# Slot count of the shared work pool `qpool` in a task-interleaved gMLP and SSD hybrid layer

A Trainium2 kernel in Tile, reviewed for correctness before it was run.

## The reference

~~~python
import jax, jax.numpy as jnp
from jax import lax
import numpy as np
D_MODEL = 1024
BATCH = 1
SEQ = 2048
DEPTH = 1
MIX_WIDTH = 2 * D_MODEL
CHUNK = 128
GMLP_WIDTH = MIX_WIDTH // 2
GMLP_HEADS = 8
GMLP_HEAD_DIM = GMLP_WIDTH // GMLP_HEADS
SSD_WIDTH = MIX_WIDTH - GMLP_WIDTH
SSD_HEAD_DIM = 64
SSD_HEADS = SSD_WIDTH // SSD_HEAD_DIM
SSD_GROUPS = 4
HEADS_PER_GROUP = SSD_HEADS // SSD_GROUPS
D_STATE = 128
CONV_WIDTH = 4
CONV_DIM = SSD_WIDTH + 2 * SSD_GROUPS * D_STATE
IN_COLS = 3 * GMLP_WIDTH + SSD_WIDTH + CONV_DIM + SSD_HEADS
SPLITS = (GMLP_WIDTH, 2 * GMLP_WIDTH, 3 * GMLP_WIDTH,
          3 * GMLP_WIDTH + SSD_WIDTH, 3 * GMLP_WIDTH + SSD_WIDTH + CONV_DIM)
EPS = 1e-6
DT_MIN = 1e-3
DT_MAX = 1e-1
kernel_name = "hymba_gmlp_ssd_hybrid"
def rms_norm(x, w):
    xf = x.astype(jnp.float32)
    y = xf * lax.rsqrt(jnp.mean(xf * xf, axis=-1, keepdims=True) + EPS)
    return (y * w.astype(jnp.float32)).astype(x.dtype)
def grouped_rms_norm(x, w, group_size):
    shp = x.shape
    xf = x.astype(jnp.float32).reshape(*shp[:-1], shp[-1] // group_size, group_size)
    y = xf * lax.rsqrt(jnp.mean(xf * xf, axis=-1, keepdims=True) + EPS)
    return (y.reshape(shp) * w.astype(jnp.float32)).astype(x.dtype)
def layer_norm(x, w, b):
    xf = x.astype(jnp.float32)
    mu = jnp.mean(xf, axis=-1, keepdims=True)
    xc = xf - mu
    y = xc * lax.rsqrt(jnp.mean(xc * xc, axis=-1, keepdims=True) + EPS)
    return (y * w.astype(jnp.float32) + b.astype(jnp.float32)).astype(x.dtype)
def causal_depthwise_conv(x, w, b):
    k, c = w.shape
    out = lax.conv_general_dilated(
        x, w[:, None, :].astype(x.dtype), window_strides=(1,), padding=[(k - 1, 0)],
        dimension_numbers=('NWC', 'WIO', 'NWC'), feature_group_count=c)
    return out + b.astype(x.dtype)
def spatial_gating(u, v, zg, v_norm_w, v_norm_b, ws, bs, out_norm_w):
    bsz, seq, _ = u.shape
    nc = seq // CHUNK
    vn = layer_norm(v, v_norm_w, v_norm_b).reshape(bsz, nc, CHUNK, GMLP_HEADS, GMLP_HEAD_DIM)
    causal = jnp.tril(jnp.ones((CHUNK, CHUNK), dtype=bool))
    ws_c = jnp.where(causal[None], ws, 0.0)
    s = jnp.einsum('hts,bcshd->bcthd', ws_c.astype(vn.dtype), vn) + bs.T[None, None, :, :, None]
    s = s.reshape(bsz, seq, GMLP_WIDTH)
    y = u * s * jax.nn.silu(zg)
    return grouped_rms_norm(y, out_norm_w, GMLP_HEAD_DIM)
def ssd_mixer(xbc, z, dt_raw, conv_w, conv_b, dt_bias, a_log, d_skip, norm_w):
    bsz, seq, _ = xbc.shape
    nc = seq // CHUNK
    f32 = jnp.float32
    xbc = jax.nn.silu(causal_depthwise_conv(xbc, conv_w, conv_b))
    xs, bm, cm = jnp.split(xbc, [SSD_WIDTH, SSD_WIDTH + SSD_GROUPS * D_STATE], axis=-1)
    xs = xs.astype(f32).reshape(bsz, nc, CHUNK, SSD_GROUPS, HEADS_PER_GROUP, SSD_HEAD_DIM)
    bm = bm.astype(f32).reshape(bsz, nc, CHUNK, SSD_GROUPS, D_STATE)
    cm = cm.astype(f32).reshape(bsz, nc, CHUNK, SSD_GROUPS, D_STATE)
    dt = jax.nn.softplus(dt_raw.astype(f32) + dt_bias.astype(f32))
    dt = dt.reshape(bsz, nc, CHUNK, SSD_GROUPS, HEADS_PER_GROUP)
    a = -jnp.exp(a_log.astype(f32)).reshape(SSD_GROUPS, HEADS_PER_GROUP)
    da_cs = jnp.cumsum(dt * a, axis=2)
    xdt = xs * dt[..., None]
    causal = jnp.tril(jnp.ones((CHUNK, CHUNK), dtype=bool))[None, None, :, :, None, None]
    seg = da_cs[:, :, :, None] - da_cs[:, :, None, :]
    decay = jnp.exp(jnp.where(causal, seg, -jnp.inf))
    cb = jnp.einsum('bclgn,bcsgn->bclsg', cm, bm)
    y_diag = jnp.einsum('bclsg,bclsgr,bcsgrp->bclgrp', cb, decay, xdt)
    decay_to_end = jnp.exp(da_cs[:, :, -1:] - da_cs)
    states = jnp.einsum('bclgn,bclgr,bclgrp->bcgrpn', bm, decay_to_end, xdt)
    chunk_decay = jnp.exp(da_cs[:, :, -1])
    def step(carry, inp):
        st, dec = inp
        return carry * dec[..., None, None] + st, carry
    init = jnp.zeros_like(states[:, 0])
    _, prev_states = lax.scan(step, init, (jnp.moveaxis(states, 1, 0), jnp.moveaxis(chunk_decay, 1, 0)))
    prev_states = jnp.moveaxis(prev_states, 0, 1)
    y_off = jnp.einsum('bclgn,bcgrpn,bclgr->bclgrp', cm, prev_states, jnp.exp(da_cs))
    d = d_skip.astype(f32).reshape(SSD_GROUPS, HEADS_PER_GROUP)[:, :, None]
    y = (y_diag + y_off + xs * d).reshape(bsz, seq, SSD_WIDTH).astype(z.dtype)
    return grouped_rms_norm(y * jax.nn.silu(z), norm_w, SSD_WIDTH // SSD_GROUPS)
def hybrid_layer(x, pre_w, w_in, v_norm_w, v_norm_b, ws, bs, gmlp_norm_w,
                 conv_w, conv_b, dt_bias, a_log, d_skip, ssd_norm_w, w_out, post_w):
    h = rms_norm(x, pre_w)
    proj = jnp.einsum('bld,dc->blc', h, w_in)
    u, v, zg, z, xbc, dt_raw = jnp.split(proj, SPLITS, axis=-1)
    y_a = spatial_gating(u, v, zg, v_norm_w, v_norm_b, ws, bs, gmlp_norm_w)
    y_b = ssd_mixer(xbc, z, dt_raw, conv_w, conv_b, dt_bias, a_log, d_skip, ssd_norm_w)
    mixed = jnp.einsum('blc,cd->bld', jnp.concatenate([y_a, y_b], axis=-1), w_out)
    return x + rms_norm(mixed, post_w)
def setup_inputs(seed: int = 0) -> dict:
    key = jax.random.key(seed)
    ks = jax.random.split(key, 18)
    nrm = jax.random.normal
    dt = jnp.exp(jax.random.uniform(ks[10], (DEPTH, SSD_HEADS)) * (np.log(DT_MAX) - np.log(DT_MIN)) + np.log(DT_MIN))
    return {
        "x": nrm(ks[0], (BATCH, SEQ, D_MODEL), jnp.float32),
        "pre_norm_w": 1.0 + 0.02 * nrm(ks[1], (DEPTH, D_MODEL)),
        "w_in": nrm(ks[2], (DEPTH, D_MODEL, IN_COLS)) * D_MODEL ** -0.5,
        "gmlp_v_norm_w": 1.0 + 0.02 * nrm(ks[3], (DEPTH, GMLP_WIDTH)),
        "gmlp_v_norm_b": 0.02 * nrm(ks[4], (DEPTH, GMLP_WIDTH)),
        "gmlp_ws": nrm(ks[5], (DEPTH, GMLP_HEADS, CHUNK, CHUNK)) * CHUNK ** -0.5,
        "gmlp_bs": 1.0 + 0.02 * nrm(ks[6], (DEPTH, GMLP_HEADS, CHUNK)),
        "gmlp_norm_w": 1.0 + 0.02 * nrm(ks[7], (DEPTH, GMLP_WIDTH)),
        "conv_w": nrm(ks[8], (DEPTH, CONV_WIDTH, CONV_DIM)) * CONV_WIDTH ** -0.5,
        "conv_b": 0.02 * nrm(ks[9], (DEPTH, CONV_DIM)),
        "dt_bias": dt + jnp.log(-jnp.expm1(-dt)),
        "a_log": jnp.log(jax.random.uniform(ks[11], (DEPTH, SSD_HEADS), minval=1.0, maxval=16.0)),
        "d_skip": 1.0 + 0.02 * nrm(ks[12], (DEPTH, SSD_HEADS)),
        "ssd_norm_w": 1.0 + 0.02 * nrm(ks[13], (DEPTH, SSD_WIDTH)),
        "w_out": nrm(ks[14], (DEPTH, MIX_WIDTH, D_MODEL)) * MIX_WIDTH ** -0.5,
        "post_norm_w": 1.0 + 0.02 * nrm(ks[15], (DEPTH, D_MODEL)),
    }
def reference(x, pre_norm_w, w_in, gmlp_v_norm_w, gmlp_v_norm_b, gmlp_ws, gmlp_bs, gmlp_norm_w,
              conv_w, conv_b, dt_bias, a_log, d_skip, ssd_norm_w, w_out, post_norm_w):
    h = x
    for i in range(DEPTH):
        h = hybrid_layer(h, pre_norm_w[i], w_in[i], gmlp_v_norm_w[i], gmlp_v_norm_b[i],
                         gmlp_ws[i], gmlp_bs[i], gmlp_norm_w[i], conv_w[i], conv_b[i],
                         dt_bias[i], a_log[i], d_skip[i], ssd_norm_w[i], w_out[i], post_norm_w[i])
    return h
_first_inputs = setup_inputs
def setup_inputs(seed=0):
    import zlib
    import numpy as np
    out = dict(_first_inputs(seed))
    spreads = {}
    factors = {'gmlp_v_norm_w': 8.0,
     'gmlp_v_norm_b': 8.0,
     'gmlp_bs': 8.0,
     'gmlp_norm_w': 5.762,
     'conv_b': 3.814,
     'd_skip': 8.0,
     'ssd_norm_w': 5.512,
     'post_norm_w': 4.049}
    for name, (base, spread) in spreads.items():
        noise = np.random.default_rng([zlib.crc32(name.encode()), seed]).standard_normal(out[name].shape)
        drawn = base * np.exp(spread * noise) if base else spread * noise
        out[name] = __import__('jax').numpy.asarray(drawn.astype(out[name].dtype))
    for name, factor in factors.items():
        out[name] = (out[name] * factor).astype(out[name].dtype)
    return out
_narrow_inputs = setup_inputs
def setup_inputs(seed=0):
    out = dict(_narrow_inputs(seed))
    wider = {'gmlp_v_norm_w': 8.88,
     'gmlp_v_norm_b': 8.59,
     'gmlp_bs': 9.19,
     'gmlp_norm_w': 4.62,
     'd_skip': 6.31,
     'ssd_norm_w': 4.68,
     'post_norm_w': 3.32}
    for name, times in wider.items():
        mean = out[name].mean()
        out[name] = (mean + times * (out[name] - mean)).astype(out[name].dtype)
    return out
_drawn_inputs = setup_inputs
def setup_inputs(seed=0):
    import zlib
    import numpy as np
    out = dict(_drawn_inputs(seed))
    spreads = {}
    factors = {}
    for name, (base, spread) in spreads.items():
        noise = np.random.default_rng([zlib.crc32(name.encode()), seed]).standard_normal(out[name].shape)
        drawn = base * np.exp(spread * noise) if base else spread * noise
        out[name] = __import__('jax').numpy.asarray(drawn.astype(out[name].dtype))
    for name, factor in factors.items():
        out[name] = (out[name] * factor).astype(out[name].dtype)
    return out
~~~

## The kernel before

This version deadlocked:

~~~text
DeadlockException: Deadlock detected!
Tile row_w_13309 (needed by I-13310, InstDMACopy from kernel.py::120) is waiting for a slot of tag 'row_w' (without tag= or offset=, a tile's tag is its name) of pool 'const' (bufs=1); all of that tag's slots are held by row_w_5541.
Tile st_ps_9138 (needed by I-9139, InstMatmult from kernel.py::369) is waiting for a slot of tag 'ps' of pool 'ps' (bufs=2); all of that tag's slots are held by s_ps_9098, y_ps_9132.
Tile v_9068 (needed by I-9069, InstDMACopy from kernel.py::424) is waiting for a slot of tag 'q' of pool 'qpool' (bufs=18); all of that tag's slots are held by v_8918, v_8922, v_9056, v_9060, v_9064, xde_9019, y_8676, y_8678, y_8702, y_8745, y_8747, y_8841, y_8945, y_8947, y_9009, y_9045, y_9047, zs_8853.
Tile a_9608 (needed by I-9609, InstActivation from kernel.py::136) is waiting for a slot of tag 'a' (without tag= or offset=, a tile's tag is its name) of pool 'apool' (bufs=3); all of that tag's slots are held by a_9429, a_9487, a_9562.
Tile acc_9738 (needed by I-9739, InstMatmult from kernel.py::140) is waiting for a slot of tag 'pj' of pool 'pj' (bufs=6); all of that tag's slots are held by acc_9437, acc_9456, acc_9463, acc_9478, acc_9708, acc_9731.
Tile b_9845 (needed by I-9846, InstActivation from kernel.py::136) is waiting for a slot of tag 'b' (without tag= or offset=, a tile's tag is its name) of pool 'bpool' (bufs=5); all of that tag's slots are held by b_9196, b_9292, b_9347, b_9434, b_9767.
[cut]
~~~

~~~python
from contextlib import ExitStack, nullcontext
import concourse.bass as bass
import concourse.tile as tile
from concourse import mybir
from concourse.masks import make_identity, make_upper_triangular
from concourse._compat import with_exitstack
F32 = mybir.dt.float32
F32R = mybir.dt.float32r
AF = mybir.ActivationFunctionType
ALU = mybir.AluOpType
PSUM = bass.MemoryType.PSUM
DRAM = bass.MemoryType.DRAM
P = 128
T = 512
NB = 4
NT = T // P
DM = 1024
KT = DM // P
NH = 16
NG = 4
HG = NH // NG
HD = 64
GC = HG * HD
WC = 512
EPS = 1e-6
RUN = 1.36
SPACE = 2.5
LOOK_A = 2
LOOK_B = 3
PAIRS = ((2, 0), (3, 1))
PRODS = {
    "M4": ([(1, 1, 1)], [(1, 1, 0), (-1, 0, 0)]),
    "M2": ([(1, 1, 0), (1, 1, 1)], [(1, 0, 0)]),
    "M5": ([(1, 0, 0), (1, 0, 1)], [(1, 1, 1)]),
    "M3": ([(1, 0, 0)], [(1, 0, 1), (-1, 1, 1)]),
    "M1": ([(1, 0, 0), (1, 1, 1)], [(1, 0, 0), (1, 1, 1)]),
    "M7": ([(1, 0, 1), (-1, 1, 1)], [(1, 1, 0), (1, 1, 1)]),
    "M6": ([(1, 1, 0), (-1, 0, 0)], [(1, 0, 0), (1, 0, 1)]),
}
SETS = (("M4", "M2"), ("M5", "M3"), ("M1", "M7"), ("M6",))
@with_exitstack
def hybrid_kernel(ctx: ExitStack, tc: tile.TileContext, x, x_t, pre_w, w_u, w_dt,
                  v_w, v_b, ws_t, bs_t, gn_w, conv_w, conv_b, dt_bias, a_log, d_skip, sn_w,
                  post_w, out):
    nc = tc.nc
    const = ctx.enter_context(tc.tile_pool(name="const", bufs=1))
    apool = ctx.enter_context(tc.tile_pool(name="apool", bufs=3))
    bpool = ctx.enter_context(tc.tile_pool(name="bpool", bufs=5))
    rpool = ctx.enter_context(tc.tile_pool(name="rpool", bufs=6))
    gpool = ctx.enter_context(tc.tile_pool(name="gpool", bufs=31))
    qpool = ctx.enter_context(tc.tile_pool(name="qpool", bufs=18))
    sm = ctx.enter_context(tc.tile_pool(name="sm", bufs=2))
    pj = ctx.enter_context(tc.tile_pool(name="pj", bufs=6, space=PSUM))
    ps = ctx.enter_context(tc.tile_pool(name="ps", bufs=2, space=PSUM))
    dram = ctx.enter_context(tc.tile_pool(name="dram", bufs=1, space=DRAM))
    def bank(name):
        return ps.tile([P, T], F32, name=name, tag="ps")
    def gfull(name):
        return gpool.tile([P, 3 + T], F32, name=name, tag="g")
    def gt(name):
        return gfull(name)[:, 0:T]
    def qt(name):
        return qpool.tile([P, GC], F32, name=name, tag="q")
    def rt(name):
        return rpool.tile([P, 2, T], F32, name=name, tag="r")
    hd = [[dram.tile([P, 2, T], F32, name=f"hd{b}_{j}") for j in range(4)] for b in range(NB)]
    ac = [{(m, j): dram.tile([P, 2, T], F32, name=f"ac{p}{m}{j}") for m in PRODS for j in range(2)
           if len(PRODS[m][0]) > 1} for p in range(2)]
    zs_d = [dram.tile([NT, P, DM], F32, name=f"zs{b}") for b in range(NB)]
    v_d = [dram.tile([NT, P, DM], F32, name=f"vd{b}") for b in range(NB)]
    raw_d = [[dram.tile([P, NB * T], F32, name=f"raw{g}_{i}") for i in range(4)] for g in range(NG)]
    y_d = [[dram.tile([P, 2, T], F32, name=f"yd{b}_{j}") for j in range(8)] for b in range(NB)]
    po_d = [[dram.tile([NT, P, WC], F32, name=f"po{b}_{n}") for n in range(2)] for b in range(NB)]
    ident = const.tile([P, P], F32, name="ident")
    make_identity(nc, ident)
    tri = const.tile([P, P], F32, name="tri")
    make_upper_triangular(nc, tri[:, :])
    ones = const.tile([P, P], F32, name="ones")
    nc.vector.memset(ones, 1.0)
    mhalf = const.tile([P, 8], F32, name="mhalf")
    nc.vector.memset(mhalf, -0.5)
    state = [const.tile([P, GC], F32, name=f"state{g % 2}") for g in range(2)]
    pre_c = const.tile([P, KT], F32, name="pre_c")
    y_c = const.tile([P, 16], F32, name="y_c")
    cw = const.tile([P, 16, 4], F32, name="cw")
    cb = const.tile([P, 16], F32, name="cb")
    hvec = const.tile([P, 3, NH], F32, name="hvec")
    na = const.tile([P, NH], F32, name="na")
    wdt = const.tile([P, KT, NH], F32, name="wdt")
    wsT = const.tile([P, 8, P], F32, name="wsT")
    SB = const.tile([P, 8, P], F32, name="SB")
    def setup():
        for i, v in enumerate((dt_bias, a_log, d_skip)):
            nc.sync.dma_start(out=hvec[:, i, :], in_=v.partition_broadcast(P))
        nc.scalar.activation(na, hvec[:, 1, :], AF.Exp)
        nc.vector.tensor_scalar(na, na, -1.0, None, ALU.mult)
        nc.sync.dma_start(out=cw, in_=conv_w)
        nc.sync.dma_start(out=cb, in_=conv_b)
        yield 60
        nc.sync.dma_start(out=y_c[:, 0:8], in_=gn_w)
        nc.sync.dma_start(out=y_c[:, 8:16], in_=sn_w)
        nc.sync.dma_start(out=wsT, in_=ws_t)
        nc.sync.dma_start(out=SB, in_=v_b.partition_broadcast(P).rearrange("p (h d) -> p h d", h=8))
        bsT = sm.tile([P, 8], F32, name="bsT", bufs=1)
        nc.sync.dma_start(out=bsT, in_=bs_t)
        yield 20
        nc.gpsimd.tensor_tensor(wsT, wsT, tri[:, :].unsqueeze(1).broadcast_to([P, 8, P]), ALU.mult)
        yield 30
        rs_ps = bank("rs_ps")
        for h in range(8):
            nc.tensor.matmul(rs_ps[:, h * 2:h * 2 + 2], lhsT=wsT[:, h, :], rhs=ones[:, 0:2], start=True, stop=True)
        rsum = sm.tile([P, 16], F32, name="rsum", bufs=1)
        nc.vector.tensor_copy(rsum, rs_ps[:, 0:16])
        for h in range(8):
            nc.vector.tensor_scalar(SB[:, h, :], SB[:, h, :], rsum[:, 2 * h:2 * h + 1], bsT[:, h:h + 1],
                                    ALU.mult, ALU.add)
    row_w = {}
    def row_weights(src):
        t = const.tile([P, DM], F32, name="row_w")
        nc.sync.dma_start(out=t, in_=src.partition_broadcast(P))
        return t
    turn = [0]
    def two_input_engine():
        turn[0] += 1
        return nc.gpsimd if turn[0] % 3 == 0 else nc.vector
    def operand(pool, name, terms, keep=None):
        first = rt("r0")
        nc.sync.dma_start(out=first, in_=terms[0][1])
        if len(terms) > 1:
            second = rt("r1")
            nc.sync.dma_start(out=second, in_=terms[1][1])
            two_input_engine().tensor_tensor(first, first, second, ALU.add if terms[1][0] > 0 else ALU.subtract)
            if keep is not None:
                nc.sync.dma_start(out=keep, in_=first)
        w = pool.tile([P, 2, 2, T], F32R, name=name)
        nc.scalar.activation(w[:, :, 0, :], first, AF.Copy)
        two_input_engine().tensor_tensor(w[:, :, 1, :], first, w[:, :, 0, :], ALU.subtract)
        return w
    def mm3(dst, a_hi, a_lo, b_hi, b_lo, first, last):
        nc.tensor.matmul(dst, lhsT=a_hi, rhs=b_hi, start=first, stop=False, skip_group_check=True)
        nc.tensor.matmul(dst, lhsT=a_hi, rhs=b_lo, start=False, stop=False, skip_group_check=True)
        return nc.tensor.matmul(dst, lhsT=a_lo, rhs=b_hi, start=False, stop=last, skip_group_check=True)
    def rsqrt_mean(ss, n, inv, name):
        ms = sm.tile([P, n], F32, name=name + "_ms")
        nc.vector.tensor_scalar(ms, ss, inv, EPS, ALU.mult, ALU.add)
        r = sm.tile([P, n], F32, name=name + "_r")
        nc.gpsimd.tensor_tensor(r, ms, mhalf[:, 0:n], ALU.pow)
        return r
    def rsqrt_mean2(ss, n, inv, name):
        tot = sm.tile([P, n], F32, name=name + "_tot")
        nc.vector.tensor_tensor(tot, ss[:, :, 0], ss[:, :, 1], ALU.add)
        return rsqrt_mean(tot, n, inv, name)
    junk = const.tile([P, WC], mybir.dt.bfloat16, name="junk")
    def sumsq(dst, src, n):
        nc.scalar.activation(junk[:, 0:n], src, AF.Square, accum_out=dst)
    tasks = []
    now = [0.0]
    last = [-9.0]
    step_end = []
    def advance(task):
        with tc.issue_after(step_end[0]) if step_end else nullcontext():
            d = next(task[1], None)
        if d is None:
            tasks.remove(task)
        else:
            task[0] = now[0] + d
    def spawn(gen, delay=0):
        task = [now[0] + delay, gen]
        tasks.append(task)
        if delay == 0:
            advance(task)
        return task
    def run_out(task):
        while task in tasks:
            advance(task)
    def run_tasks():
        due = [t for t in tasks if t[0] <= now[0]]
        if due and now[0] >= last[0] + SPACE:
            last[0] = now[0]
            advance(min(due, key=lambda t: t[0]))
    def load_x(b):
        for c in range(NT):
            for n in range(2):
                xt = gt("xt")
                nc.sync.dma_start(out=xt, in_=x[(b * NT + c) * P:(b * NT + c + 1) * P, n * WC:(n + 1) * WC])
                yield c, n, xt
    def prep(b):
        ss = sm.tile([P, NT, 2], F32, name="x_ss")
        dg = gt("dg").rearrange("p (c n) -> p c n", c=NT)
        for c, n, xt in load_x(b):
            sumsq(ss[:, c, n:n + 1], xt, WC)
        r = rsqrt_mean2(ss, NT, 1.0 / DM, "x")
        nc.vector.tensor_tensor(dg, ident[:, :].unsqueeze(1).broadcast_to([P, NT, P]),
                                r[:, :].unsqueeze(2).broadcast_to([P, NT, P]), ALU.mult)
        if b:
            yield 0
        rp = bank("r_ps")
        nc.tensor.matmul(rp, lhsT=ones, rhs=dg.rearrange("p c n -> p (c n)"), start=True, stop=True)
        rb = gt("rb")
        nc.vector.tensor_copy(rb, rp)
        dtp = bank("dt_ps")
        for j in range(4):
            h = rt("h")
            nc.sync.dma_start(out=h, in_=x_t[b, j])
            for kk in range(2):
                k = 2 * j + kk
                nc.vector.scalar_tensor_tensor(h[:, kk, :], h[:, kk, :], pre_c[:, k:k + 1], rb, ALU.mult, ALU.mult)
            nc.sync.dma_start(out=hd[b][j], in_=h)
            for kk in range(2):
                k = 2 * j + kk
                for c in range(NT):
                    nc.tensor.matmul(dtp[:, c * NH:(c + 1) * NH], lhsT=h[:, kk, c * P:(c + 1) * P], rhs=wdt[:, k, :],
                                     start=k == 0 and c == 0, stop=k == KT - 1 and c == NT - 1, skip_group_check=True)
            if b:
                yield 0
        d = sm.tile([P, NG, NT, HG], F32, name=f"dt{b}", bufs=1)
        bias = hvec[:, 0, :].rearrange("p (g h) -> p g h", g=NG)
        for c in range(NT):
            nc.vector.tensor_tensor(d[:, :, c, :], dtp[:, c * NH:(c + 1) * NH].rearrange("p (g h) -> p g h", g=NG),
                                    bias, ALU.add)
        spawn(dt_chain(b, d), 20)
    dts = {}
    def dt_chain(b, d):
        shp = [P, NG, NT, HG]
        v1 = sm.tile(shp, F32, name="dt_v1", bufs=1)
        v2 = sm.tile(shp, F32, name="dt_v2", bufs=1)
        v3 = sm.tile(shp, F32, name="dt_v3", bufs=1)
        nc.scalar.activation(v1, d, AF.Abs)
        nc.scalar.activation(v1, v1, AF.Exp, scale=-1.0)
        nc.vector.tensor_scalar(v2, v1, 2.0, None, ALU.add)
        nc.vector.reciprocal(v2, v2)
        nc.vector.tensor_tensor(v1, v1, v2, ALU.mult)
        nc.vector.tensor_tensor(v2, v1, v1, ALU.mult)
        nc.vector.tensor_scalar(v3, v2, 1.0 / 17, None, ALU.mult)
        for n in (15, 13, 11, 9, 7, 5, 3):
            nc.vector.scalar_tensor_tensor(v3, v3, 1.0 / n, v2, ALU.add, ALU.mult)
        nc.vector.scalar_tensor_tensor(v3, v3, 1.0, v1, ALU.add, ALU.mult)
        nc.vector.tensor_scalar(v3, v3, 2.0, None, ALU.mult)
        nc.vector.scalar_tensor_tensor(d, d, 0.0, v3, ALU.max, ALU.add)
        da = v1
        na_v = na[:, :].rearrange("p (g h) -> p g h", g=NG)
        for c in range(NT):
            nc.vector.tensor_tensor(da[:, :, c, :], d[:, :, c, :], na_v, ALU.mult)
        yield 9
        n64 = NG * NT * HG
        cps = bank("cs_ps")
        da_f = da[:, :, :, :].rearrange("p g c h -> p (g c h)")
        nc.tensor.matmul(cps[:, 0:n64], lhsT=tri, rhs=da_f, start=True, stop=True)
        nc.tensor.matmul(cps[:, n64:2 * n64], lhsT=ones, rhs=da_f, start=True, stop=True)
        cs = sm.tile([P, n64], F32, name=f"cs{b}", bufs=1)
        nc.vector.tensor_copy(cs, cps[:, 0:n64])
        rest = sm.tile([P, n64], F32, name="rest", bufs=1)
        nc.vector.tensor_tensor(rest, cps[:, n64:2 * n64], cs, ALU.subtract)
        ex = sm.tile([P, 2, n64], F32, name=f"ex{b}", bufs=1)
        nc.scalar.activation(ex[:, :, :].rearrange("p a n -> p (a n)"), cps[:, 0:2 * n64], AF.Exp)
        nc.scalar.activation(rest, rest, AF.Exp)
        dte = sm.tile(shp, F32, name=f"dte{b}", bufs=1)
        nc.vector.tensor_tensor(dte, d, rest[:, :].rearrange("p (g c h) -> p g c h", g=NG, c=NT), ALU.mult)
        yield 0
        tps = bank("cst_ps")
        nc.tensor.transpose(out=tps[0:n64, 0:P], in_=cs, identity=ident)
        rows = qt("rows")[0:n64, 0:P]
        nc.vector.tensor_copy(rows, tps[0:n64, 0:P])
        scr = dram.tile([n64, P], F32, name=f"scr{b}")
        nc.sync.dma_start(out=scr, in_=rows)
        dts[b] = dict(dt=d, dte=dte, cs=cs, ex=ex, scr=scr)
    def hv(t, g, c):
        return t[:, g, c, :].unsqueeze(2).broadcast_to([P, HG, HD])
    def ev(t, i, g, c):
        o = (g * NT + c) * HG
        return t[:, i, o:o + HG].unsqueeze(2).broadcast_to([P, HG, HD])
    def h4(ap):
        return ap.rearrange("p (h d) -> p h d", h=HG)
    raw_in = set()
    def conv(b, g, res):
        for i in range(4):
            ti = (2 * g, 2 * g + 1, 8 + g, 12 + g)[i]
            raw = gfull("cv_raw")
            if b:
                nc.sync.dma_start(out=raw, in_=raw_d[g][i][:, b * T - 3:(b + 1) * T])
            else:
                nc.vector.memset(raw[:, 0:3], 0.0)
                nc.sync.dma_start(out=raw[:, 3:3 + T], in_=raw_d[g][i][:, 0:T])
            cv = gt("cv_out")
            nc.gpsimd.tensor_scalar(cv, raw[:, 0:T], cw[:, ti, 0:1], cb[:, ti:ti + 1], ALU.mult, ALU.add)
            for j in range(1, 4):
                nc.vector.scalar_tensor_tensor(cv, raw[:, j:j + T], cw[:, ti, j:j + 1], cv, ALU.mult, ALU.add)
            nc.scalar.activation(cv, cv, AF.Silu)
            res.append(cv)
            if i % 2:
                yield 2
    def ssd_stream():
        order = [(b, 0) for b in range(2)] + [(b, 0) for b in range(2, 4)] + [(b, 1) for b in range(4)]
        order = order + [(b, g + 2) for b, g in order]
        for n, (b, g) in enumerate(order):
            while not all((bb, g) in raw_in for bb in range(b + 1)):
                yield 5
            res = []
            yield from conv(b, g, res)
            yield from ssd(b, g, res)
    def ssd(b, g, res):
        x0, x1, bT, cT = res
        d = dts[b]
        def decay(c):
            o = (g * NT + c) * HG
            E = gt("E").rearrange("p (h l) -> p h l", h=HG)
            nc.sync.dma_start(out=E, in_=d["scr"][o:o + HG, :].rearrange("h l -> (h l)").partition_broadcast(P)
                              .rearrange("p (h l) -> p h l", h=HG))
            nc.vector.tensor_tensor(E, E, d["cs"][:, o:o + HG].unsqueeze(2).broadcast_to([P, HG, P]), ALU.subtract)
            nc.vector.tensor_scalar(E, E, 0.0, None, ALU.min)
            nc.scalar.activation(E, E, AF.Exp)
            return E
        def load_zs(c):
            z = qt("zs")
            nc.sync.dma_start(out=z, in_=zs_d[b][c, :, g * GC:(g + 1) * GC])
            return z
        Es = [decay(0), decay(1)]
        zs = [load_zs(0), load_zs(1)]
        xtok = []
        for half in range(2):
            tp = bank("xt_tp")
            for i, xx in enumerate((x0, x1)):
                for cc in range(2):
                    c = 2 * half + cc
                    nc.tensor.transpose(out=tp[:, cc * GC + i * P:cc * GC + (i + 1) * P],
                                        in_=xx[:, c * P:(c + 1) * P], identity=ident)
            xt = gt("xtok")
            nc.scalar.activation(xt, tp, AF.Copy)
            xtok += [xt[:, 0:GC], xt[:, GC:2 * GC]]
        yield 3
        btok = gt("btok")
        tp = bank("bt_tp")
        for c in range(NT):
            nc.tensor.transpose(out=tp[:, c * P:(c + 1) * P], in_=bT[:, c * P:(c + 1) * P], identity=ident)
        nc.scalar.activation(btok, tp, AF.Copy)
        cbp = bank("cb_ps")
        for c in range(NT):
            cs = slice(c * P, (c + 1) * P)
            nc.tensor.matmul(cbp[:, cs], lhsT=bT[:, cs], rhs=cT[:, cs], start=True, stop=True)
        cbm = gt("cbm").rearrange("p (c n) -> p c n", c=NT)
        nc.vector.tensor_tensor(cbm, cbp[:, :].rearrange("p (c n) -> p c n", c=NT),
                                tri[:, :].unsqueeze(1).broadcast_to([P, NT, P]), ALU.mult)
        ss = sm.tile([P, NT], F32, name="s_ss")
        st = state[g % 2]
        yg = []
        def operands(c):
            E = Es[c]
            nc.vector.tensor_tensor(E, E, cbm[:, c, :].unsqueeze(1).broadcast_to([P, HG, P]), ALU.mult)
            xc = h4(xtok[c])
            xdt = qt("xdt")
            nc.vector.tensor_tensor(h4(xdt[:, :]), xc, hv(d["dt"], g, c), ALU.mult)
            xde = qt("xde")
            nc.gpsimd.tensor_tensor(h4(xde[:, :]), xc, hv(d["dte"], g, c), ALU.mult)
            dsk = hvec[:, 2, g * HG:(g + 1) * HG].unsqueeze(2).broadcast_to([P, HG, HD])
            nc.gpsimd.tensor_tensor(xc, xc, dsk, ALU.mult)
            return E, xdt, xde
        ops = operands(0)
        yield 5
        for c in range(NT):
            E, xdt, xde = ops
            first = b == 0 and c == 0
            yps = bank("y_ps")
            for h in range(HG):
                nc.tensor.matmul(yps[:, h * HD:(h + 1) * HD], lhsT=E[:, h, :], rhs=xdt[:, h * HD:(h + 1) * HD],
                                 start=True, stop=True)
            if not first:
                nc.tensor.matmul(yps[:, GC:2 * GC], lhsT=cT[:, c * P:(c + 1) * P], rhs=st, start=True, stop=True)
            sps = bank("st_ps")
            nc.tensor.matmul(sps[:, 0:GC], lhsT=btok[:, c * P:(c + 1) * P], rhs=xde, start=True, stop=True)
            if first:
                nc.vector.tensor_copy(st, sps[:, 0:GC])
            else:
                nc.gpsimd.tensor_tensor(h4(st[:, :]), h4(st[:, :]), ev(d["ex"], 1, g, c), ALU.mult)
                nc.vector.tensor_tensor(st, st, sps[:, 0:GC], ALU.add)
            y = qt("y")
            nc.vector.tensor_tensor(y, yps[:, 0:GC], xtok[c], ALU.add)
            if not first:
                yo = qt("yo")
                nc.vector.tensor_tensor(h4(yo[:, :]), h4(yps[:, GC:2 * GC]), ev(d["ex"], 0, g, c), ALU.mult)
                nc.gpsimd.tensor_tensor(y, y, yo, ALU.add)
            nc.gpsimd.tensor_tensor(y, y, zs[c], ALU.mult)
            sumsq(ss[:, c:c + 1], y, GC)
            yg.append(y)
            if c + 2 < NT:
                Es.append(decay(c + 2))
                zs.append(load_zs(c + 2))
            if c + 1 < NT:
                ops = operands(c + 1)
                yield 5
        r = rsqrt_mean(ss, NT, 1.0 / GC, "s")
        for c in range(NT):
            nc.vector.tensor_scalar(yg[c], yg[c], r[:, c:c + 1], None, ALU.mult)
        yield 8
        yield from y_tiles(b, yg, 4 + g)
    def y_tiles(b, yg, j):
        for i in range(2):
            tp = bank("y_tp")
            for c in range(NT):
                nc.tensor.transpose(out=tp[:, c * P:(c + 1) * P], in_=yg[c][:, i * P:(i + 1) * P], identity=ident)
            yT = gt("yT")
            nc.scalar.activation(yT, tp, AF.Copy, scale=y_c[:, 2 * j + i:2 * j + i + 1])
            nc.sync.dma_start(out=y_d[b][j][:, i, :], in_=yT)
            if i == 0:
                yield 0
    v_mv = {}
    vst = [sm.tile([P, NT, 2, 6], F32, name=f"v_st{b}", bufs=1) for b in range(NB)]
    def v_stats(b):
        mv = sm.tile([P, NT, 2], F32, name=f"v_mv{b}", bufs=1)
        for c in range(NT):
            nc.vector.bn_aggr(mv[:, c, :], vst[b][:, c, :, :])
        ms = sm.tile([P, NT], F32, name="v_ms")
        nc.vector.tensor_scalar(ms, mv[:, :, 1], 1.0, EPS, ALU.mult, ALU.add)
        r = sm.tile([P, NT], F32, name=f"v_r{b}", bufs=1)
        nc.gpsimd.tensor_tensor(r, ms, mhalf[:, 0:NT], ALU.pow)
        v_mv[b] = mv, r
        yield 0
    gate = {}
    def spatial(b, hp):
        cols = slice(hp * GC, (hp + 1) * GC)
        mv, r = v_mv[b]
        v = []
        for c in range(NT):
            vc = qt("v")
            nc.sync.dma_start(out=vc, in_=v_d[b][c, :, cols])
            nc.vector.scalar_tensor_tensor(vc, vc, mv[:, c, 0:1], row_w["v"][:, cols], ALU.subtract, ALU.mult)
            nc.scalar.activation(vc, vc, AF.Copy, scale=r[:, c:c + 1])
            v.append(vc)
        yield 8
        yg = []
        for half in range(2):
            sps = bank("s_ps")
            for cc in range(2):
                c = 2 * half + cc
                for i in range(2):
                    h = 2 * hp + i
                    nc.tensor.matmul(sps[:, cc * 256 + i * P:cc * 256 + (i + 1) * P], lhsT=wsT[:, h, :],
                                     rhs=v[c][:, i * P:(i + 1) * P], start=True, stop=True)
            for cc in range(2):
                y = qt("y")
                nc.vector.tensor_tensor(y, sps[:, cc * 256:(cc + 1) * 256],
                                        SB[:, 2 * hp:2 * hp + 2, :].rearrange("p h d -> p (h d)"), ALU.add)
                yg.append(y)
            if half == 0:
                yield 0
        gate[b, hp] = yg
    spatial_task = {}
    g_ss = {}
    def gate_in(b, hp, c, t):
        if c == 0:
            run_out(spatial_task[b, hp])
            g_ss[b, hp] = sm.tile([P, NT, 2], F32, name="g_ss")
        y, ss = gate[b, hp][c], g_ss[b, hp]
        nc.vector.tensor_tensor(y, y, t[:, 0:GC], ALU.mult)
        sg = qt("sg")
        nc.scalar.activation(sg, t[:, GC:2 * GC], AF.Silu)
        nc.gpsimd.tensor_tensor(y, y, sg, ALU.mult)
        for i in range(2):
            sumsq(ss[:, c, i:i + 1], y[:, i * P:(i + 1) * P], P)
        if c == NT - 1:
            spawn(gate_out(b, hp), 4)
    def gate_out(b, hp):
        yg, ss = gate[b, hp], g_ss[b, hp]
        r = rsqrt_mean(ss[:, :, :].rearrange("p c i -> p (c i)"), NT * 2, 1.0 / P, "g")
        for c in range(NT):
            for i in range(2):
                nc.vector.tensor_scalar(yg[c][:, i * P:(i + 1) * P], yg[c][:, i * P:(i + 1) * P],
                                        r[:, 2 * c + i:2 * c + i + 1], None, ALU.mult)
        yield 8
        yield from y_tiles(b, yg, hp)
    def stage(t, in_psum, func=AF.Copy):
        if not in_psum and func == AF.Copy:
            return t
        s = gt("stage")
        nc.scalar.activation(s, t, func)
        return s
    def use_z(u):
        def f(b, n, c, t, in_psum):
            s = stage(t, in_psum, AF.Silu)
            nc.sync.dma_start(out=zs_d[b][c, :, n * WC:(n + 1) * WC], in_=s)
        return f
    def use_xbc(u):
        def f(b, n, i, t, in_psum):
            g = 2 * u + n
            nc.sync.dma_start(out=raw_d[g][i][:, b * T:(b + 1) * T], in_=stage(t, in_psum))
            if i == 3:
                raw_in.add((b, g))
        return f
    def use_v(u):
        done = {}
        def f(b, n, c, t, in_psum):
            s = stage(t, in_psum)
            nc.vector.bn_stats(vst[b][:, c, n, :], s)
            nc.sync.dma_start(out=v_d[b][c, :, n * WC:(n + 1) * WC], in_=s)
            done[b] = done.get(b, 0) + 1
            if done[b] == 2 * NT:
                spawn(v_stats(b))
        return f
    def use_uz(u):
        def f(b, n, c, t, in_psum):
            gate_in(b, 2 * u + n, c, t)
        return f
    def use_o0(u):
        def f(b, n, c, t, in_psum):
            nc.sync.dma_start(out=po_d[b][n][c], in_=stage(t, in_psum))
        return f
    def use_o1(u):
        o, oss = {}, {}
        def f(b, n, c, t, in_psum):
            if not row_w.get("post_in"):
                row_w["post"] = row_weights(post_w)
                row_w["post_in"] = True
            if b not in oss:
                oss[b] = sm.tile([P, NT, 2], F32, name=f"o_ss{b}", bufs=1)
            ss = oss[b]
            oc = gt("o")
            nc.sync.dma_start(out=oc, in_=po_d[b][n][c])
            (nc.vector if in_psum else two_input_engine()).tensor_tensor(oc, oc, t, ALU.add)
            sumsq(ss[:, c, n:n + 1], oc, WC)
            two_input_engine().tensor_tensor(oc, oc, row_w["post"][:, n * WC:(n + 1) * WC], ALU.mult)
            o[b, c, n] = oc
            if (b, c, 1 - n) in o:
                r = rsqrt_mean2(ss[:, c:c + 1, :], 1, 1.0 / DM, "o")
                rows = slice((b * NT + c) * P, (b * NT + c + 1) * P)
                for m in (1 - n, n):
                    h = slice(m * WC, (m + 1) * WC)
                    xr = gt("xres")
                    nc.sync.dma_start(out=xr, in_=x[rows, h])
                    nc.vector.scalar_tensor_tensor(xr, o[b, c, m], r, xr, ALU.mult, ALU.add)
                    nc.sync.dma_start(out=out[rows, h], in_=xr)
        return f
    UNITS = [("h", use_z(0), False, True), ("h", use_xbc(0), True, True), ("h", use_xbc(1), True, True),
             ("h", use_v(0), False, True), ("h", use_uz(0), False, True), ("h", use_uz(1), False, True),
             ("s", use_o0(0), False, True), ("g", use_o1(0), False, False)]
    def a_piece(kind, p, m, k, j):
        b = PAIRS[p][m]
        if kind == "h":
            return hd[b][2 * k + j]
        return y_d[b][(4 if kind == "s" else 0) + 2 * k + j]
    def make_a(u, p, name, j):
        kind, terms = UNITS[u][0], PRODS[name][0]
        if kind == "h" and u > 0 and len(terms) > 1:
            return operand(apool, "a", [(1, ac[p][name, j])])
        keep = ac[p][name, j] if kind == "h" and len(terms) > 1 else None
        return operand(apool, "a", [(s, a_piece(kind, p, m, k, j)) for s, m, k in terms], keep)
    def make_b(u, name, j):
        return operand(bpool, "b", [(s, w_u[u, k, n, j]) for s, k, n in PRODS[name][1]])
    steps = []
    for u, (_, _, _, zigzag) in enumerate(UNITS):
        if zigzag:
            order = [(p, s) for s in SETS for p in range(2)]
        else:
            order = [(p, s) for p in range(2) for s in SETS]
        for p, s in order:
            for name in s:
                for j in range(2):
                    steps.append((u, p, name, j))
    made_a, made_b = {}, {}
    looked = [0, 0]
    def b_key(i):
        u, p, name, j = steps[i]
        return (u, name, j) if UNITS[u][3] else (u, p, name, j)
    def look_ahead(i):
        while looked[0] < len(steps) and looked[0] <= i + LOOK_A:
            n = looked[0]
            made_a[n] = make_a(*steps[n])
            looked[0] += 1
        while looked[1] < len(steps) and looked[1] <= i + LOOK_B:
            n = looked[1]
            u, p, name, j = steps[n]
            if b_key(n) not in made_b:
                made_b[b_key(n)] = make_b(u, name, j)
            looked[1] += 1
    live = {}
    def after(u, p, name, c, acc):
        use = UNITS[u][1]
        m1, m2 = PAIRS[p]
        t = live.setdefault((u, p, c), {})
        if name == "M4":
            t["q"] = gt("q_c")
            nc.scalar.activation(t["q"], acc, AF.Copy)
        elif name == "M2":
            t["k"] = gt("k_c")
            nc.scalar.activation(t["k"], acc, AF.Copy)
            use(m2, 0, c, t["k"], False)
        elif name == "M5":
            nc.vector.tensor_tensor(t["q"], t["q"], acc, ALU.subtract)
        elif name == "M3":
            use(m1, 1, c, acc, True)
            nc.vector.tensor_tensor(t["k"], acc, t["k"], ALU.subtract)
            nc.gpsimd.tensor_tensor(t["k"], t["k"], t["q"], ALU.add)
        elif name == "M1":
            nc.vector.tensor_tensor(t["k"], t["k"], acc, ALU.add)
        elif name == "M7":
            nc.vector.tensor_tensor(t["q"], t["q"], acc, ALU.add)
            use(m1, 0, c, t["q"], False)
        else:
            nc.vector.tensor_tensor(t["k"], t["k"], acc, ALU.add)
            use(m2, 1, c, t["k"], False)
    WANTED = ((0, 0, 0), (1, 0, 4), (2, 1, 8), (3, 1, 12), (2, 0, 16), (3, 0, 20), (0, 1, 22), (1, 1, 24))
    nc.sync.dma_start(out=pre_c, in_=pre_w)
    nc.sync.dma_start(out=wdt, in_=w_dt)
    spawn(prep(0))
    spawn(setup())
    spawn(prep(1), 1)
    spawn(prep(2), 16)
    spawn(prep(3), 30)
    accs = {}
    starts = {}
    for i, (u, p, name, j) in enumerate(steps):
        if u not in starts:
            starts[u] = i
            if u == 1:
                spawn(ssd_stream(), 30)
            if u == 3:
                row_w["v"] = row_weights(v_w)
        for uu in (4, 5):
            for b, n, at in WANTED:
                if i == (uu * 28) + at - 2:
                    spatial_task[b, 2 * (uu - 4) + n] = spawn(spatial(b, 2 * (uu - 4) + n), 1)
        look_ahead(i)
        channels = UNITS[u][2]
        s = next(s for s in SETS if name in s)
        first = name == s[0]
        A, B = made_a.pop(i), made_b[b_key(i)]
        for c in range(NT):
            if first and j == 0:
                accs[c] = pj.tile([P, T], F32, name="acc", tag="pj")
            cs = slice(c * P, (c + 1) * P)
            for kk in range(2):
                a, b_ = A[:, kk], B[:, kk]
                st, en = first and j == 0 and kk == 0, j == 1 and kk == 1
                if channels:
                    m = mm3(accs[c], b_[:, 0, cs], b_[:, 1, cs], a[:, 0, :], a[:, 1, :], st, en)
                else:
                    m = mm3(accs[c], a[:, 0, cs], a[:, 1, cs], b_[:, 0, :], b_[:, 1, :], st, en)
            step_end[:] = [m.ins]
            now[0] += RUN
            if j == 1:
                after(u, p, name, c, accs[c])
            run_tasks()
    while tasks:
        now[0] += 2.6
        run_tasks()
def layout(inputs):
    import numpy as np
    g = {k: np.asarray(v) for k, v in inputs.items()}
    w, wo = g["w_in"][0], g["w_out"][0]
    u, v, zg, z, xbc, dt = np.split(w, [1024, 2048, 3072, 4096, 6144], axis=1)
    xs, bm, cm = np.split(xbc, [1024, 1536], axis=1)
    uz = [np.concatenate([a, c], axis=1) for a, c in zip(np.split(u, 4, 1), np.split(zg, 4, 1))]
    xb = [np.concatenate(t, axis=1) for t in zip(np.split(xs, 4, 1), np.split(bm, 4, 1), np.split(cm, 4, 1))]
    pair = lambda a, c: np.concatenate([a, c], axis=1)
    units = [z, pair(xb[0], xb[1]), pair(xb[2], xb[3]), v, pair(uz[0], uz[1]), pair(uz[2], uz[3]), wo[1024:], wo[:1024]]
    cut = lambda a: a.reshape(2, 2, 2, P, 2, WC).transpose(0, 4, 1, 3, 2, 5)
    cols = lambda a: a.reshape(-1, P).T
    xt = g["x"][0].reshape(NB, T, 4, 2, P).transpose(0, 2, 4, 3, 1)
    res = dict(
        x=g["x"][0], x_t=xt, pre_w=cols(g["pre_norm_w"][0]), w_u=np.stack([cut(a) for a in units]),
        w_dt=dt.reshape(KT, P, NH).transpose(1, 0, 2),
        v_w=g["gmlp_v_norm_w"][0], v_b=g["gmlp_v_norm_b"][0], ws_t=g["gmlp_ws"][0].transpose(2, 0, 1),
        bs_t=g["gmlp_bs"][0].T, gn_w=cols(g["gmlp_norm_w"][0]),
        conv_w=g["conv_w"][0].T.reshape(16, P, 4).transpose(1, 0, 2), conv_b=cols(g["conv_b"][0]),
        dt_bias=g["dt_bias"][0], a_log=g["a_log"][0], d_skip=g["d_skip"][0], sn_w=cols(g["ssd_norm_w"][0]),
        post_w=g["post_norm_w"][0])
    return {k: np.ascontiguousarray(a) for k, a in res.items()}
def kernel(**inputs):
    import concourse.bacc as bacc
    from concourse.bass_utils import run_bass_kernel_spmd
    arrays = layout(inputs)
    nc = bacc.Bacc("TRN2", target_bir_lowering=False, num_devices=1)
    args = {k: nc.dram_tensor(k, a.shape, mybir.dt.from_np(a.dtype), kind="ExternalInput").ap()
            for k, a in arrays.items()}
    args["out"] = nc.dram_tensor("out", arrays["x"].shape, F32, kind="ExternalOutput").ap()
    with tile.TileContext(nc, schedule_with_timeline_sim=True) as tc:
        hybrid_kernel(tc, **args)
    r = run_bass_kernel_spmd(nc, [arrays], core_ids=[0])
    return r.results[0]["out"].reshape(inputs["x"].shape)
~~~

## The change

The kernel computes the whole hybrid layer. It runs projections as seven-product block matmuls in split float32r and threads the SSD scan, spatial gating, normalisation and dt work between the matmul steps as generator tasks. The tag `q` holds the 256-column tiles that the gating tasks and the SSD stream share. The change raises its slots from 18 to 24, so that several gates in flight plus one SSD pass have room at once and the build can order all tiles.

~~~diff
--- before.py
+++ after.py
@@ -47,9 +47,9 @@
     apool = ctx.enter_context(tc.tile_pool(name="apool", bufs=3))
     bpool = ctx.enter_context(tc.tile_pool(name="bpool", bufs=5))
     rpool = ctx.enter_context(tc.tile_pool(name="rpool", bufs=6))
     gpool = ctx.enter_context(tc.tile_pool(name="gpool", bufs=31))
-    qpool = ctx.enter_context(tc.tile_pool(name="qpool", bufs=18))
+    qpool = ctx.enter_context(tc.tile_pool(name="qpool", bufs=24))
     sm = ctx.enter_context(tc.tile_pool(name="sm", bufs=2))
     pj = ctx.enter_context(tc.tile_pool(name="pj", bufs=6, space=PSUM))
     ps = ctx.enter_context(tc.tile_pool(name="ps", bufs=2, space=PSUM))
     dram = ctx.enter_context(tc.tile_pool(name="dram", bufs=1, space=DRAM))
~~~

## The check

The check is the build for the chip, then a run in the instruction-level simulator with its race detector on. The run must end, and the outputs must be finite and agree with the reference within bounds. The ways it can end:

A. it passes
B. a data race: two accesses to the same memory (SBUF, PSUM or DRAM) that nothing orders, a PSUM bank conflict among them
C. a semaphore race: a wait that different increments can meet, or an increment or clear that is not ordered with a wait and can change what the wait sees
D. deadlock or hang: instructions wait on each other for ever, whether the build finds the cycle, the simulator stops, or the run times out
E. NaN or inf turns up in an output or on the way
F. wrong values: finite, but they differ from the reference by more than the check allows
G. a read of memory that was never written or still holds another tile's data, or an access out of bounds
H. the build refuses the kernel: no space, an operand or instruction that the hardware rules do not allow, or a check of the builder such as low-precision accumulation
I. the chip stops the program with an error

## The review, before the run

**Slots of tag `q`, the reason for the change.** First writes of a tag follow code order. If liveness in code order stays within `bufs` for every tag, the build of this kernel, straight code with no Tile loop or `If`, cannot deadlock.

The reported ids let the task clock be rebuilt. When saturated, one task runs per two `c` iterations and the earliest due task goes first.
- `v_9068` belongs to the gate wanted at 24 of unit 4.
- Live at that point are four gates of 4 tiles each. The SSD pass holds 6: three `y`, one `zs`, `xdt` and `xde`. That makes 22, against 18 before.
- The `sg` tile in `gate_in` adds one, so the peak is 23.
- The oldest gate of the four leaves at its second `y_tiles` half, before the first gate of unit 5 loads its `v`.
- Carrying the clock through unit 5 never gives five gates. So 23 ≤ 24.

**Other tags.**
- `a`: three live with `LOOK_A = 2`. `b`: at most four of five.
- `pj`: four of six.
- `ps`: two, for `y_ps` with `st_ps`; `dt_ps` is gone before `ssd_stream` starts.
- `g`: 16 for `q_c`/`k_c`, about 8 for SSD, and a few transients, of 31.
- `g_ss`: two of two, because each earlier `gate_out` reaches `rsqrt_mean` before a third gate opens.
- `row_w`: the last `spatial` read precedes unit 7.

**Space.** Per partition: const 18.1 KB, a 24.6, b 41.0, r 24.6, g 64.5, q 24.6, sm 8.3. The total is about 205.6 KB. The Trainium skill's SBUF page gives about 208 KiB usable (212,992 bytes), so it fits.

**DRAM order.** `hd[3][2]` is written at clock 53.04 and read by the look-ahead at 54.4. That is tight but ordered. `raw_in` guards the conv reads. `v_stats(0)` runs at step 25 of unit 3, before the first `spatial`.

**PSUM.** The `dtp` bank uses one `start` for all columns. Later first matmuls find cleared bits and overwrite, which is sound. The other `ps` banks use single-shot groups on disjoint columns.

**Initialisation, the least trusted place.** The start-up order is:

`nc.sync.dma_start(out=pre_c, in_=pre_w)`
`nc.sync.dma_start(out=wdt, in_=w_dt)`
`spawn(prep(0))`
`spawn(setup())`

`spawn` with delay 0 calls `advance` at once. In `prep` every yield sits under `if b:`, so `prep(0)` runs to its end inside that one call.

Its end reads `bias = hvec[:, 0, :].rearrange(...)` in the four adds that form `d`. The only writer of `hvec` is `setup`, through `nc.sync.dma_start(out=hvec[:, i, :], ...)`, and it is traced afterwards. `pre_c` and `wdt` were moved ahead of `prep(0)`; `hvec` was not.

Dependency tracking therefore sees a read followed by a write and keeps them in that order. The add reads bytes nothing has written. The simulator holds NaN there, so all of `dt0` is NaN.

The poison spreads: `dt_chain(0)` passes it to `cs0`, `ex0` and `dte0`. Block 0's SSD output is then NaN, and the carried `state` takes it to blocks 1 to 3. `ALU.max` with 0 does not save it, because the `v3` term added afterwards is NaN too.

The earlier build got SSD passes scheduled that depend on this `d`, so the build does not reject the early read. The deadlock simply stopped the kernel before any value was computed. `prep(1)` to `prep(3)` and all uses of `na` come after `setup` and are safe.

**Numerics elsewhere.** The hi/lo split with three products, the softplus series and the bounded decay exponent look sound.

The failure should surface as NaN in the simulator. If the tool names the unwritten read instead, it would be G.

Chances: A 7, B 2, C 1, D 8, E 50, F 3, G 25, H 3, I 1.

Forecast: E

## The result

The version read memory that it had not written, or went out of bounds.

~~~text
RuntimeError: Attempt to read data for sbuf tensor hvec_204 (id: 16) accessed memory that's uninitialized
~~~

## The repair

A later version passed the same check. Against the failing version:

~~~diff
--- before.py
+++ after.py
@@ -90,10 +90,6 @@
     wsT = const.tile([P, 8, P], F32, name="wsT")
     SB = const.tile([P, 8, P], F32, name="SB")
     def setup():
-        for i, v in enumerate((dt_bias, a_log, d_skip)):
-            nc.sync.dma_start(out=hvec[:, i, :], in_=v.partition_broadcast(P))
-        nc.scalar.activation(na, hvec[:, 1, :], AF.Exp)
-        nc.vector.tensor_scalar(na, na, -1.0, None, ALU.mult)
         nc.sync.dma_start(out=cw, in_=conv_w)
         nc.sync.dma_start(out=cb, in_=conv_b)
         yield 60
@@ -175,7 +171,7 @@
             advance(task)
     def run_tasks():
         due = [t for t in tasks if t[0] <= now[0]]
-        if due and now[0] >= last[0] + SPACE:
+        if due and now[0] >= last[0] + (SPACE if len(due) == 1 else RUN):
             last[0] = now[0]
             advance(min(due, key=lambda t: t[0]))
     def load_x(b):
@@ -189,6 +185,11 @@
         dg = gt("dg").rearrange("p (c n) -> p c n", c=NT)
         for c, n, xt in load_x(b):
             sumsq(ss[:, c, n:n + 1], xt, WC)
+        if b == 0:
+            for i, v in enumerate((dt_bias, a_log, d_skip)):
+                nc.sync.dma_start(out=hvec[:, i, :], in_=v.partition_broadcast(P))
+            nc.scalar.activation(na, hvec[:, 1, :], AF.Exp)
+            nc.vector.tensor_scalar(na, na, -1.0, None, ALU.mult)
         r = rsqrt_mean2(ss, NT, 1.0 / DM, "x")
         nc.vector.tensor_tensor(dg, ident[:, :].unsqueeze(1).broadcast_to([P, NT, P]),
                                 r[:, :].unsqueeze(2).broadcast_to([P, NT, P]), ALU.mult)
@@ -288,7 +289,7 @@
             nc.scalar.activation(cv, cv, AF.Silu)
             res.append(cv)
             if i % 2:
-                yield 2
+                yield 0
     def ssd_stream():
         order = [(b, 0) for b in range(2)] + [(b, 0) for b in range(2, 4)] + [(b, 1) for b in range(4)]
         order = order + [(b, g + 2) for b, g in order]
@@ -390,8 +391,8 @@
         r = rsqrt_mean(ss, NT, 1.0 / GC, "s")
         for c in range(NT):
             nc.vector.tensor_scalar(yg[c], yg[c], r[:, c:c + 1], None, ALU.mult)
-        yield 8
-        yield from y_tiles(b, yg, 4 + g)
+        spawn(y_tiles(b, yg, 4 + g), 6)
+        yield 0
     def y_tiles(b, yg, j):
         for i in range(2):
             tp = bank("y_tp")
~~~

## Which parts matter

Each of these was run through the same check:

- the repair without its part at lines 93 to 96 (from `for i, v in enumerate((dt_bias, a_log, d_skip)):`) of the failing version: passed the check
- the repair without its part at lines 291 to 291 (from `yield 2`) of the failing version: passed the check
- the repair without its part at lines 393 to 394 (from `yield 8`) of the failing version: passed the check
- only the part of the repair at lines 93 to 96 (from `for i, v in enumerate((dt_bias, a_log, d_skip)):`) of the failing version: was refused by the build ("  line 670, in kernel: with tile.TileContext(nc, schedule_with_timeline_sim=True) as tc:")
- only the part of the repair at lines 192 to 192 (from `r = rsqrt_mean2(ss, NT, 1.0 / DM, "x")`) of the failing version: produced NaN or inf ("NonfiniteError: yd1_7_159 has 131072 nan elements, 100%")
- the repair without its part at lines 178 to 178 (from `if due and now[0] >= last[0] + SPACE:`) of the failing version: produced NaN or inf ("NonfiniteError: yd3_7_175 has 131072 nan elements, 100%")

## Why

**The fault.** `hvec` is read in code order before anything writes it. The main body runs `spawn(prep(0))` and then `spawn(setup())`. With `delay == 0`, `spawn` calls `advance` at once. Every yield in `prep` stands under `if b:`, so for `b = 0` that one call runs the generator to its end.

Near its end stand `bias = hvec[:, 0, :].rearrange("p (g h) -> p g h", g=NG)` and four adds that use it. The only writer, `nc.sync.dma_start(out=hvec[:, i, :], in_=v.partition_broadcast(P))`, stood in `setup`, which is traced later. Tile keeps the traced order, so the load is a write after the read. The add met unwritten bytes, and the simulator refused the read and named `hvec_204`.

The change to `qpool` is not at fault. With 24 slots the build ended and the simulator started, so the deadlock was gone.

**What removes it.** The lines inserted before `r = rsqrt_mean2(ss, NT, 1.0 / DM, "x")` load `hvec` and form `na` inside `prep(0)`, ahead of the adds. With only that part, the `hvec` message is gone and the run gets further. This is a cure, because the write now precedes the read.

Deleting the old lines from `setup` is tidying. The repair passes without it, since `setup` then only writes the same values again. The deletion alone leaves `hvec` with no writer, and the build refused that version. The reason is not in the printed text.

**A second fault behind the first.** With only the load moved, the run stopped at "yd1_7_159 has 131072 nan elements, 100%". That is 128 × 2 × 512, the whole tile `y_d[1][7]`, the SSD output of block 1, group 3.

Unit 6 reads it in `a_piece`, and nothing there waits for the SSD stream. `raw_in` guards only the conv loads. M4 of pair 1 at `j = 1` is step 6·28 + 5 = 173. `look_ahead` traces its load at step 171, task clock 171 · 5.44 ≈ 930.

Block 1, group 3 is the 14th pass of the stream. `SPACE = 2.5` against ticks of 1.36 gives one task per 2.72. Units 4 and 5 leave about 118 turns up to that load. The sixteen gates want up to 96 of them, at three for `spatial` and three for `gate_out`. By a rough count the stream at the start of unit 4 still needs about 36 of its own, more than is left, which points to the read being traced before the write.

The line `if due and now[0] >= last[0] + SPACE:` decides this. The repair without its change failed again, at `yd3_7`. That tile is loaded at step 179, for step 181, and belongs to the stream's last pass. The failing tile moved later in the common order of reads and passes, as a late stream predicts. The new line lets a task run on every tick when more than one is due. It only makes the stream early enough; no guard ties the load to the write.

The changes at `yield 2` and `yield 8` can each be left out and the check still passes. Whether both can go together was not run. The smallest repair these runs suggest is the moved load plus the new spacing (not run as a pair).

**Not settled.** The NaN messages do not name the reading instruction, so reading unwritten DRAM is inferred from the order of steps and passes.

## On a chip

Yes, by the code: the add would take whatever bytes `hvec` held in place of `dt_bias`, which, wherever those bytes are not `dt_bias` already, gives a wrong `dt0` and wrong SSD output for block 0, carried on through `state`. The early load of `y_d` would likewise fetch whatever that DRAM held, and nothing in the kernel would flag it. No run on a chip is shown, and no skill page cited here says what unwritten SBUF or DRAM holds.

## The review in hindsight

The review found the cause exactly: `prep(0)` runs to its end inside `spawn`, and `hvec` is written only later in `setup`. It chose E where the result was G. The step that went wrong is "The simulator holds NaN there, so all of `dt0` is NaN". It took for granted that an unwritten SBUF read goes through and yields NaN, although its last remark allowed the other outcome. The code could not settle which of the two the tool reports.

Its conclusion that 24 slots of `q` suffice was borne out, since the build ended; no run shows the peak of 23 itself.

There is a real gap. The paragraph on DRAM order checked `hd`, the conv loads and `v_stats`, but not `y_d`, which unit 6 reads through `a_piece`. Reading `a_piece` would have shown that nothing orders that read, and counting the passes of `ssd_stream` against its load at step 171 would have suggested that the task turns run short. By the inference above, this second fault stopped the version that had only the load moved.

## What to carry to other kernels

When generators are traced through a scheduler of tasks, list for each tile its first write and first read in the order the code is traced; a generator with no reachable yield runs whole in its first advance, which here is the `spawn` call itself when `delay` is 0. A producer that is merely expected to be early enough needs a count of its turns against the step of the first read, or an explicit guard such as `raw_in`. When a deadlock is cleared, review the kernel as if it had never run, because faults behind the deadlock may appear one after another.
